# A change to a kernel

A Trainium2 kernel in Tile. Each change is traced through the code before it is run; then its result is given, and at the end why.

## The inputs

From the reference program:

~~~python
D_MODEL = 2048
BATCH = 1
SEQ = 256
DEPTH = 1
HEAD_DIM = 128
N_ATTN_HEADS = 8
ATTN_WIDTH = N_ATTN_HEADS * HEAD_DIM
CONV_CHANNELS = D_MODEL - ATTN_WIDTH
CONV_GROUPS = 8
MIX_WIDTH = ATTN_WIDTH + CONV_CHANNELS
IN_COLS = 3 * ATTN_WIDTH + 2 * CONV_CHANNELS
MOBA_BLOCK = 256
MOBA_TOPK = 3
Q_CHUNK = 64
CONV_WIDTH = 31
D_FF = 4 * D_MODEL
RMS_EPS = 1e-6
LN_EPS = 1e-5
kernel_name = 'hybrid_moba_conformer_layer'
_drawn_inputs = setup_inputs
def setup_inputs(seed: int = 0) -> dict:
    key = jax.random.key(seed)
    ks = jax.random.split(key, 14)
    f32 = jnp.float32
    def nrm(k, shape, scale):
        return jax.random.normal(k, shape, f32) * scale
    def gain(k, shape):
        return 1.0 + 0.02 * jax.random.normal(k, shape, f32)
    return {
        'x': nrm(ks[0], (BATCH, SEQ, D_MODEL), 1.0),
        'g_mix_pre': gain(ks[1], (DEPTH, D_MODEL)),
        'w_in': nrm(ks[2], (DEPTH, D_MODEL, IN_COLS), D_MODEL ** -0.5),
        'b_glu': nrm(ks[3], (DEPTH, 2 * CONV_CHANNELS), 0.02),
        'w_dw': nrm(ks[4], (DEPTH, CONV_WIDTH, CONV_CHANNELS), CONV_WIDTH ** -0.5),
        'b_dw': nrm(ks[5], (DEPTH, CONV_CHANNELS), 0.02),
        'ln_conv_g': gain(ks[6], (DEPTH, CONV_CHANNELS)),
        'ln_conv_b': nrm(ks[7], (DEPTH, CONV_CHANNELS), 0.02),
        'w_out': nrm(ks[8], (DEPTH, MIX_WIDTH, D_MODEL), MIX_WIDTH ** -0.5),
        'g_mix_post': gain(ks[9], (DEPTH, D_MODEL)),
        'g_ffn_pre': gain(ks[10], (DEPTH, D_MODEL)),
        'w_ff1': nrm(ks[11], (DEPTH, D_MODEL, D_FF), D_MODEL ** -0.5),
        'w_ff2': nrm(ks[12], (DEPTH, D_FF, D_MODEL), D_FF ** -0.5),
        'g_ffn_post': gain(ks[13], (DEPTH, D_MODEL)),
    }
def setup_inputs(seed=0):
    import zlib
    import numpy as np
    out = dict(_drawn_inputs(seed))
    spreads = {}
    factors = {'g_mix_pre': 3.007,
     'b_glu': 3.7,
     'ln_conv_g': 12.554,
     'ln_conv_b': 13.633,
     'g_mix_post': 3.733,
     'g_ffn_pre': 13.565,
     'g_ffn_post': 17.232,
     'b_dw': 5.899}
    for name, (base, spread) in spreads.items():
        noise = np.random.default_rng([zlib.crc32(name.encode()), seed]).standard_normal(out[name].shape)
        drawn = base * np.exp(spread * noise) if base else spread * noise
        out[name] = __import__('jax').numpy.asarray(drawn.astype(out[name].dtype))
    for name, factor in factors.items():
        out[name] = (out[name] * factor).astype(out[name].dtype)
    return out
~~~

## The kernel

This version passes the check below.

~~~python
from collections import deque
from contextlib import ExitStack
from functools import partial
import concourse.bass as bass
import concourse.tile as tile
from concourse import mybir
from concourse.masks import make_identity
from concourse._compat import with_exitstack
F32 = mybir.dt.float32
F32R = mybir.dt.float32r
BF16 = mybir.dt.bfloat16
AF = mybir.ActivationFunctionType
ALU = mybir.AluOpType
AX = mybir.AxisListType
P = 128
S = 256
NT = S // P
D = 2048
KD = D // P
AW = 1024
NH = 8
HD = 128
CC = 1024
GC = CC // P
CW = 31
PAD = CW - 1
FF = 8192
G = 512
CH = 1024
RMS_EPS = 1e-6
LN_EPS = 1e-5
MASKED = -1e36
@with_exitstack
def tile_hybrid_layer(
    ctx: ExitStack,
    tc: tile.TileContext,
    x: bass.AP,
    xt: bass.AP,
    vecs: bass.AP,
    weights: bass.AP,
    g_mix_post: bass.AP,
    g_ffn_post: bass.AP,
    out: bass.AP,
):
    nc = tc.nc
    x2, out2 = x[0], out[0]
    const = ctx.enter_context(tc.tile_pool(name="const", bufs=1))
    wpool = ctx.enter_context(tc.tile_pool(name="wpool", bufs=1))
    apool = ctx.enter_context(tc.tile_pool(name="apool", bufs=1))
    stat = ctx.enter_context(tc.tile_pool(name="stat", bufs=2))
    pmain = ctx.enter_context(tc.tile_pool(name="pmain", bufs=2, space=bass.MemoryType.PSUM))
    paux = ctx.enter_context(tc.tile_pool(name="paux", bufs=4, space=bass.MemoryType.PSUM))
    ones = const.tile([P, P], F32, name="ones")
    nc.vector.memset(ones, 1.0)
    eps4 = const.tile([P, 1], F32, name="eps4")
    nc.vector.memset(eps4, 4.0 * RMS_EPS)
    warm = const.tile([P, 1], F32, name="warm")
    nc.scalar.activation(warm, eps4, AF.Sigmoid)
    ph2 = None
    def aux(name):
        return paux.tile([P, G], F32, tag="aux", name=name)
    for _ in range(WARM):
        nc.tensor.matmul(aux("warm")[:, :P], ones, ones, start=True, stop=True)
    def acc():
        return pmain.tile([P, 2, G], F32, tag="mm", name="mm")
    due = {}
    fillers = deque()
    rate, credit = [RATE[0]], [0]
    clock = [0]
    def later(n, fn, *args):
        due.setdefault(clock[0] + n, deque()).append((fn, args))
    def tick():
        clock[0] += 1
        for fn, args in due.pop(clock[0], ()):
            fn(*args)
        credit[0] = min(credit[0] + rate[0], len(fillers))
        while credit[0] >= 1:
            credit[0] -= 1
            fillers.popleft()()
    low_engines = [(nc.vector,)]
    chunks = [0]
    words = [0]
    def load_raw(nk, width):
        n = nk * width
        chunk, at = divmod(words[0], CH)
        words[0] += n
        raw = wpool.tile([P, CH], F32, tag="raw", name="raw", bufs=RAW_BUFS)
        tc.keep_in_program_order(nc.sync.dma_start(raw[:, :n], weights[chunk, :, at:at + n]))
        return raw[:, :n]
    def load_w(nk, width):
        n = nk * width
        def view(t):
            return t[:, :n].rearrange("p (k c) -> p k c", k=nk)
        raw = load_raw(nk, width)
        hi = wpool.tile([P, CH], F32R, tag="whi", name="whi", bufs=SPLIT_BUFS)
        lo = wpool.tile([P, CH], F32R, tag="wlo", name="wlo", bufs=SPLIT_BUFS)
        nc.scalar.activation(hi[:, :n], raw, AF.Copy)
        chunks[0] += 1
        low_engines[0][chunks[0] % len(low_engines[0])].tensor_sub(lo[:, :n], raw, hi[:, :n].bitcast(F32))
        return view(hi), view(lo)
    def mm_rows(ps, a, ak, t, wh, wl, nk, first, last, pin=False):
        tok = slice(t * P, (t + 1) * P)
        for j in range(nk):
            h, l = a[:, ak + j, 0, tok], a[:, ak + j, 1, tok]
            m = nc.tensor.matmul(ps, h, wh[:, j, :], start=first and j == 0, stop=False)
            if pin and j == 0:
                tc.keep_in_program_order(m)
            nc.tensor.matmul(ps, h, wl[:, j, :], start=False, stop=False)
            nc.tensor.matmul(ps, l, wh[:, j, :], start=False, stop=last and j == nk - 1)
    def group_rows(a, ak0, nk, stagger=0, on_first=None, during=(), on_half=None):
        ps = acc()
        pt = [ps[:, t, :] for t in range(NT)]
        if on_half:
            pt[1] = [aux("half")[:, :S] for _ in range(2)]
        elif stagger:
            pt[1] = acc()[:, 1, :]
        def second(half, ak, wh, wl, first, last):
            cs = slice(half * S, (half + 1) * S)
            mm_rows(pt[1][half], a, ak, 1, wh[:, :, cs], wl[:, :, cs], 2, first, last)
        held = []
        for k in range(0, nk, 2):
            wh, wl = load_w(2, G)
            first, last = k == 0, k == nk - 2
            mm_rows(pt[0], a, ak0 + k, 0, wh, wl, 2, first, last)
            if k >= nk - 2 * stagger:
                held.append((ak0 + k, wh, wl, first, last))
            elif on_half:
                for half in range(2):
                    second(half, ak0 + k, wh, wl, first, last)
            else:
                mm_rows(pt[1], a, ak0 + k, 1, wh, wl, 2, first, last)
            if not (last and held):
                tick()
        if held:
            on_first(pt[0])
        if on_half:
            for half in range(2):
                for args in held:
                    second(half, *args)
                on_half(half, pt[1][half])
        elif held:
            for n, (ak, wh, wl, first, last) in enumerate(held):
                mm_rows(pt[1], a, ak, 1, wh, wl, 2, first, last, pin=True)
                if n < len(during):
                    during[n]()
                tick()
        return pt[1] if stagger else ps
    def mm_cols(ps, a, ak, wh, wl, nk, first, last, tok=slice(0, S), low=True, pin=False):
        for j in range(nk):
            for b in range(2):
                o = ps[:, b, :].rearrange("p (h s) -> p h s", h=2)
                cs = slice(b * P, (b + 1) * P)
                st, en = first and j == 0, last and j == nk - 1
                def with_low():
                    if low:
                        nc.tensor.matmul(o[:, 0, :], wl[:, j, cs], a[:, ak + j, 0, :],
                                         start=False, stop=False)
                if en:
                    with_low()
                m = nc.tensor.matmul(o[:, :, tok], wh[:, j, cs], a[:, ak + j, :, tok], start=st, stop=en)
                if pin and j == 0 and b == 0:
                    tc.keep_in_program_order(m)
                if not en:
                    with_low()
    def group_cols(a):
        ps = acc()
        for c in range(KD // 4):
            mm_cols(ps, a, 4 * c, *load_w(4, 2 * P), 4, c == 0, c == KD // 4 - 1)
            tick()
        return ps
    def mm_words(ps, a, ak, nk, first, last):
        w = load_raw(nk, 2 * P).rearrange("p (k c) -> p k c", k=nk)
        for j in range(nk):
            for b in range(2):
                nc.tensor.matmul(ps[:, b, :S], w[:, j, b * P:(b + 1) * P], a[:, ak + j, :],
                                 start=first and j == 0, stop=last and j == nk - 1)
    def group_words(a):
        ps = acc()
        for c in range(KD // 4):
            mm_words(ps, a, 4 * c, 4, c == 0, c == KD // 4 - 1)
            tick()
        return ps[:, :, :S]
    def first_cols(a, during, done):
        ps, held = (acc(), acc()), []
        per = KD // 4
        for n in range(2 * per):
            g, c = divmod(n, per)
            args = (ps[g], a, 4 * c, *load_w(4, 2 * P), 4, c == 0, c == per - 1)
            if n < len(during):
                mm_cols(*args[:-1], False, tok=slice(0, P), low=False)
                during[n]()
                held.append(args)
            if n < len(during) - 1:
                continue
            for args in (held if n < len(during) else (args,)):
                if n < len(during):
                    mm_cols(*args[:-2], False, args[-1], tok=slice(P, S), pin=True)
                else:
                    mm_cols(*args)
                if args[0] is ps[0] and args[-1]:
                    done(ps[0])
                tick()
        return ps[1]
    def merged(pool, ps, z=None, scale=1.0):
        tb = pool.tile([P, 2, S], F32, tag="tb", name="tb", bufs=2)
        nc.scalar.activation(tb, ps[:, :, S:], AF.Copy, scale=scale)
        if z is None:
            z = pool.tile([P, 2, S], F32, tag="z", name="z", bufs=4 if pool is ph2 else 2)
        nc.vector.scalar_tensor_tensor(z, ps[:, :, :S], scale, tb, op0=ALU.mult, op1=ALU.add)
        return z
    def over(a, n):
        return a[:, None, :].to_broadcast([P, n, S])
    def rsqrt_row(ss, prev4, name):
        v4 = stat.tile([P, 1], F32, name=f"v4_{name}")
        nc.vector.tensor_scalar(v4, ss, -4.0 / D, prev4, op0=ALU.mult, op1=ALU.subtract)
        y = stat.tile([P, 1], F32, name=f"y_{name}")
        nc.scalar.activation(y, ss, AF.Sqrt, scale=4.0 / D, bias=prev4)
        nc.vector.reciprocal(y, y)
        t = stat.tile([P, 1], F32, name=f"t_{name}")
        nc.vector.tensor_scalar(t, v4, y, y, op0=ALU.mult, op1=ALU.mult)
        r = stat.tile([P, 1], F32, name=f"r_{name}")
        nc.vector.tensor_scalar(r, t, 3.0, y, op0=ALU.add, op1=ALU.mult)
        return r
    def sums_before(cols, n, name):
        s = stat.tile([P, 1], F32, name=f"sb_{name}")
        nc.vector.reduce_sum(s, cols[:, :n], axis=AX.X)
        p4 = stat.tile([P, 1], F32, name=f"p4_{name}")
        nc.vector.tensor_scalar(p4, s, 4.0 / D, 4.0 * RMS_EPS, op0=ALU.mult, op1=ALU.add)
        return p4
    def square_sum(dst, src):
        junk = stat.tile([P, G], BF16, name="junk", bufs=1)
        nc.scalar.activation(junk[:, :src.shape[-1]], src, AF.Square, accum_out=dst)
    def token_rows(rs, dst):
        p = aux("prow")
        for t in range(NT):
            nc.tensor.transpose(p[:, t * P:(t + 1) * P], rs[t].to_broadcast([P, P]), ident)
        nc.vector.tensor_copy(dst, p[:, :S])
    cols = const.tile([P, NVEC], F32, name="cols")
    ident = const.tile([P, P], F32, name="ident")
    make_identity(nc, ident)
    def col(name, j):
        return cols[:, VEC_AT[name] + j:VEC_AT[name] + j + 1]
    def tap_col(g, k):
        return col("taps", g * CW + k)
    last_hi = [None]
    def high(dst, kb, src, gain, tok):
        last_hi[0] = nc.scalar.activation(dst[:, kb, 0, tok], src, AF.Copy, scale=gain)
    def low(dst, kb, src, gain, tok):
        nc.vector.scalar_tensor_tensor(dst[:, kb, 1, tok], src, gain,
                                       dst[:, kb, 0, tok].bitcast(F32),
                                       op0=ALU.mult, op1=ALU.subtract)
    xa = apool.tile([P, KD, 2, S], F32R, tag="a", name="xa")
    p1 = ExitStack()
    ph1 = p1.enter_context(tc.tile_pool(name="ph1", bufs=1))
    xg = ph1.tile([P, KD, S], F32, tag="ma", name="xg")
    def x_piece(k0, nk):
        at, to = KD + k0 * S if k0 else 0, KD + (k0 + nk) * S
        tc.keep_in_program_order(nc.sync.dma_start(xraw[:, at:to], xt[:, at:to]))
        v = xraw[:, to - nk * S:to].rearrange("p (k s) -> p k s", k=nk)
        for j in range(nk):
            nc.vector.tensor_scalar_mul(xg[:, k0 + j, :], v[:, j, :], xraw[:, k0 + j:k0 + j + 1])
        sq = ph1.tile([P, 4, S], F32, tag=("v", "pT")[k0 // 4 % 2], name="xsq", bufs=2)
        nc.gpsimd.tensor_mul(sq[:, :nk, :], v, v)
        n = nk
        while n > 1:
            n //= 2
            nc.gpsimd.tensor_add(sq[:, :n, :], sq[:, :n, :], sq[:, n:2 * n, :])
        if k0:
            nc.gpsimd.tensor_add(totx, totx, sq[:, 0, :])
        else:
            nc.gpsimd.tensor_copy(totx, sq[:, 0, :])
    Rx = const.tile([P, S], F32, name="Rx")
    r_x = []
    def lnt(name):
        return ph1.tile([P, S], F32, tag="lnt", name=name, bufs=4)
    totx = lnt("totx")
    def x_columns():
        p = aux("pss")
        for t in range(NT):
            nc.tensor.matmul(p[:, t:t + 1], totx[:, t * P:(t + 1) * P], ones[:, :1], start=True, stop=True)
        for t in range(NT):
            ss = stat.tile([P, 1], F32, name="ssx")
            nc.vector.tensor_copy(ss, p[:, t:t + 1])
            r_x.append(rsqrt_row(ss, eps4, f"x{t}"))
    dist = const.tile([P, 3 * P], F32, name="dist")
    def distances():
        for n, at in ((1, 0), (2, P)):
            tc.keep_in_program_order(
                nc.gpsimd.iota(dist[:, at:at + n * P], pattern=[[1, n * P]], base=-at,
                               channel_multiplier=-1, allow_small_or_imprecise_dtypes=True))
        dmask = ph1.tile([P, 3 * P], F32, tag="sc", name="dmask", bufs=2)
        nc.gpsimd.tensor_scalar(dmask, dist, 0.0, MASKED, op0=ALU.is_gt, op1=ALU.mult)
        nc.gpsimd.tensor_add(dist, dist, dmask)
    def first_groups():
        ps = (acc(), acc())
        z = [ph1.tile([P, 2, S], F32, tag="z", name="z", bufs=2) for _ in range(2)]
        k = 0
        for nk in FIRST:
            x_piece(k, nk)
            for g in range(2):
                mm_words(ps[g], xg, k, nk, k == 0, k + nk == KD)
                tick()
                if k + nk == KD:
                    nc.scalar.activation(z[g], ps[g][:, :, :S], AF.Copy)
            k += nk
        return z
    def split(dst, kb, n, src):
        hi = dst[:, kb:kb + n, 0, :]
        nc.scalar.activation(hi, src, AF.Copy)
        nc.vector.tensor_sub(dst[:, kb:kb + n, 1, :], src, hi.bitcast(F32))
    def split_x():
        token_rows(r_x, Rx)
        for k in range(0, KD, 4):
            xn = ph1.tile([P, 4, S], F32, tag="v", name="xn", bufs=2)
            nc.vector.tensor_mul(xn, xg[:, k:k + 4, :], over(Rx, 4))
            split(xa, k, 4, xn)
    def tap_work(g):
        yp = []
        def first():
            yp.append(aux("yp").rearrange("p (b s) -> p b s", b=2))
            for b in range(2):
                nc.scalar.activation(yp[0][:, b, :], hpad[:, g + b, :S], AF.Identity,
                                     scale=tap_col(g + b, 0), bias=col("bdw", g + b))
        def tap(b, k):
            nc.vector.scalar_tensor_tensor(yp[0][:, b, :], hpad[:, g + b, k:k + S], tap_col(g + b, k),
                                           yp[0][:, b, :], op0=ALU.mult, op1=ALU.add)
        def done():
            nc.scalar.activation(y[:, g:g + 2, :], yp[0], AF.Copy)
        fillers.insert(max(0, len(fillers) - AHEAD), first)
        fillers.extend(partial(tap, b, k) for b in range(2) for k in range(1, CW))
        fillers.append(done)
    def gate_out(z, g):
        sig = ph1.tile([P, 2, S], F32, tag="sig", name="sig")
        for b in range(2):
            nc.scalar.activation(sig[:, b, :], z[:, b, :], AF.Sigmoid, bias=col("bglu", GC + g + b))
        return sig
    def value_out(z, g, sig):
        for b in range(2):
            nc.vector.scalar_tensor_tensor(hpad[:, g + b, PAD:], z[:, b, :], col("bglu", g + b),
                                           sig[:, b, :], op0=ALU.add, op1=ALU.mult)
        tap_work(g)
    def glu(zg, zv, g):
        for z in (zg, zv):
            nc.gpsimd.tensor_mul(z, z, over(Rx, 2))
        value_out(zv, g, gate_out(zg, g))
    xraw = apool.tile([P, GC * (2 * S + PAD)], F32, tag="yx", name="xraw")
    zg, zv = first_groups()
    tc.keep_in_program_order(nc.sync.dma_start(cols, vecs))
    x_columns()
    later(1, split_x)
    distances()
    yx = apool.tile([P, GC * (2 * S + PAD)], F32, tag="yx", name="yx")
    hpad = yx[:, :GC * (S + PAD)].rearrange("p (g s) -> p g s", g=GC)
    y = yx[:, GC * (S + PAD):].rearrange("p (g s) -> p g s", g=GC)
    nc.gpsimd.memset(hpad[:, :, :PAD], 0.0)
    later(2, glu, zg, zv, 0)
    ps = group_words(xg)
    z = ph1.tile([P, 2, S], F32, tag="z", name="z", bufs=2)
    nc.vector.tensor_mul(z, ps, over(Rx, 2))
    low_engines[0], rate[0] = (nc.gpsimd,), RATE[1]
    for i in range(1, 4):
        sig = gate_out(z if i == 1 else merged(ph1, group_cols(xa)), 2 * i)
        value_out(merged(ph1, group_cols(xa)), 2 * i, sig)
    low_engines[0], rate[0] = (nc.vector, nc.gpsimd), RATE[2]
    def head_cols(ps, scale, tag):
        return merged(ph1, ps, ph1.tile([P, 2, S], F32, tag=tag, name=tag), scale)
    def scores(pair, qT, kT, pT):
        sc = ph1.tile([P, 2, 3 * P], F32, tag="sc", name="sc", bufs=2)
        mx = stat.tile([P, 2, 2], F32, name="mx")
        sm = stat.tile([P, 2, 2], F32, name="sm")
        for h in range(2):
            p = aux("psc")
            nc.tensor.matmul(p[:, :P], qT[:, h, :P], kT[:, h, :P], start=True, stop=True)
            nc.tensor.matmul(p[:, P:3 * P], qT[:, h, P:], kT[:, h, :], start=True, stop=True)
            slope = 2.0 ** (-8.0 * (2 * pair + h + 1) / NH)
            nc.vector.scalar_tensor_tensor(sc[:, h, :], dist, slope, p[:, :3 * P],
                                           op0=ALU.mult, op1=ALU.add)
        nc.vector.reduce_max(mx[:, :, 0], sc[:, :, :P], axis=AX.X)
        nc.vector.reduce_max(mx[:, :, 1], sc[:, :, P:], axis=AX.X)
        nc.vector.tensor_scalar_mul(mx, mx, -1.0)
        parts = [(h, t, sc[:, h, :P] if t == 0 else sc[:, h, P:]) for h in range(2) for t in range(NT)]
        for h, t, s in parts:
            nc.scalar.activation(s, s, AF.Exp, bias=mx[:, h, t:t + 1], accum_out=sm[:, h, t:t + 1])
        nc.vector.reciprocal(sm, sm)
        for h, t, s in parts:
            nc.vector.tensor_scalar_mul(s, s, sm[:, h, t:t + 1])
        later(3, weights_t, sc, pT)
    def weights_t(sc, pT):
        for h in range(2):
            p = aux("ppt")
            for j in range(3):
                nc.tensor.transpose(p[:, j * P:(j + 1) * P], sc[:, h, j * P:(j + 1) * P], ident)
            nc.scalar.activation(pT[:, h, :], p[:, :3 * P], AF.Copy)
    def values(half, pTs, v):
        for b in range(2):
            p = aux("pav").rearrange("p (j s) -> p j s", j=2)
            for j in range(2):
                h = 2 * b + j
                hs = slice(h * HD, (h + 1) * HD)
                nc.tensor.matmul(p[:, j, :], v[:, 0, hs], pTs[b][:, j, :2 * P], start=True, stop=False)
                nc.tensor.matmul(p[:, j, P:], v[:, 1, hs], pTs[b][:, j, 2 * P:], start=False, stop=True)
            split(ma, 4 * half + 2 * b, 2, p)
    def channel_mean(src, name):
        tot = lnt(f"tot_{name}")
        nc.vector.reduce_sum(tot, src.rearrange("p g s -> p s g"), axis=AX.X)
        p = aux(f"pm_{name}")
        nc.tensor.matmul(p[:, :S], ones, tot, start=True, stop=True)
        return p[:, :S]
    ysq = hpad[:, :, :S]
    def ln_1():
        mu = lnt("mu")
        nc.vector.tensor_scalar_mul(mu, channel_mean(y, "mu"), 1.0 / CC)
        nc.vector.tensor_sub(y, y, over(mu, GC))
        nc.scalar.activation(ysq, y, AF.Square)
    def ln_2():
        var = channel_mean(ysq, "var")
        v1 = lnt("v1")
        nc.vector.tensor_scalar(v1, var, 1.0 / CC, LN_EPS, op0=ALU.mult, op1=ALU.add)
        rs = lnt("rs")
        nc.scalar.activation(rs, v1, AF.Sqrt)
        nc.vector.reciprocal(rs, rs)
        tn = lnt("tn")
        nc.vector.tensor_mul(tn, rs, rs)
        nc.vector.tensor_mul(tn, tn, v1)
        nc.vector.tensor_scalar(tn, tn, -0.5, 1.5, op0=ALU.mult, op1=ALU.add)
        nc.vector.tensor_mul(rs, rs, tn)
        nc.vector.tensor_mul(y, y, over(rs, GC))
        for g in range(GC):
            last = nc.scalar.activation(ysq[:, g, :], y[:, g, :], AF.Silu,
                                        bias=col("lnb", g), scale=col("lng", g))
        with tc.issue_after(last.ins):
            nc.scalar.activation(warm, eps4, AF.Sqrt)
        for b in range(4):
            split(ma, GC + 2 * b, 2, ysq[:, 2 * b:2 * b + 2, :])
    def ln_when_ready():
        if fillers:
            later(1, ln_when_ready)
        else:
            low_engines[0] = (nc.vector,)
            ln_1()
            later(4, ln_2)
    ma = ph1.tile([P, KD, 2, S], F32R, tag="ma", name="ma")
    for half in range(2):
        pTs = []
        for b in range(2):
            qT = head_cols(group_cols(xa), HD ** -0.5, "qT")
            kT = head_cols(group_cols(xa), 1.0, "kT")
            pT = ph1.tile([P, 2, 3 * P], F32, tag="pT", name="pT", bufs=2)
            pTs.append(pT)
            later(3, scores, 2 * half + b, qT, kT, pT)
        if half:
            later(1, ln_when_ready)
        ps = group_rows(xa, 0, KD)
        v = ph1.tile([P, NT, G], F32, tag="v", name="v", bufs=2)
        nc.scalar.activation(v, ps, AF.Copy)
        later(1, values, half, pTs, v)
    gains = [ph1.tile([P, G], F32, tag=tag, name="gains") for tag in ("qT", "kT", "sig")]
    gains.append(ph1.tile([P, G], F32, tag="z", name="gains", bufs=2))
    for n in range(4):
        nc.gpsimd.dma_start(gains[n], g_mix_post[:, n * G:(n + 1) * G].to_broadcast([P, G]))
    part = []
    for c in range(3):
        ps = group_rows(ma, 0, NH)
        pc = ph1.tile([P, NT, G], F32, tag="v" if c < 2 else "pT", name="part", bufs=2)
        nc.scalar.activation(pc, ps, AF.Copy)
        part.append(pc)
    mg = ph1.tile([P, NT, G], F32, tag="pT", name="mg", bufs=2)
    xs = apool.tile([P, NT, D], F32, tag="yx", name="xs")
    nc.gpsimd.dma_start(xs, x2.rearrange("(t p) d -> p t d", p=P))
    ssq = [stat.tile([P, 4], F32, name=f"ssq{t}") for t in range(NT)]
    for c in range(3):
        ps = group_rows(ma, NH, GC)
        pc = part[c]
        nc.vector.tensor_add(pc, ps, pc)
        for t in range(NT):
            square_sum(ssq[t][:, c:c + 1], pc[:, t, :])
            nc.gpsimd.tensor_mul(pc[:, t, :], pc[:, t, :], gains[c])
    part.append(mg)
    p4m = [None] * NT
    ha = apool.tile([P, KD, 2, S], F32R, tag="a", name="ha")
    r_f = [None] * NT
    def mix_scale(t, ps):
        square_sum(ssq[t][:, 3:4], ps)
        r = rsqrt_row(ssq[t][:, 3:4], p4m[t], f"m{t}")
        for c in range(3):
            hidden(t, r, c)
        tc.keep_in_program_order(nc.vector.tensor_mul(mg[:, t, :], ps, gains[3]))
        hidden(t, r, 3)
    def hidden(t, r, c):
        hs = xs[:, t, c * G:(c + 1) * G]
        nc.vector.scalar_tensor_tensor(hs, part[c][:, t, :], r, hs, op0=ALU.mult, op1=ALU.add)
    def hidden_t(t, c):
        tok = slice(t * P, (t + 1) * P)
        pt = aux("pt")
        blocks = [(kb, pt[:, j * P:(j + 1) * P], col("gffn", kb))
                  for j, kb in enumerate(range(4 * c, 4 * c + 4))]
        for kb, src, gain in blocks:
            nc.tensor.transpose(src, xs[:, t, kb * P:(kb + 1) * P], ident)
        for kb, src, gain in blocks:
            high(ha, kb, src, gain, tok)
        for kb, src, gain in blocks:
            low(ha, kb, src, gain, tok)
    def hidden_scale(t):
        ss = stat.tile([P, 4], F32, name="ssh")
        with tc.issue_after(last_hi[0].ins):
            for c in range(4):
                square_sum(ss[:, c:c + 1], xs[:, t, c * G:(c + 1) * G])
        tot = stat.tile([P, 1], F32, name="toth")
        nc.vector.reduce_sum(tot, ss, axis=AX.X)
        r_f[t] = rsqrt_row(tot, eps4, f"h{t}")
    def before_last():
        for t in range(NT):
            p4m[t] = sums_before(ssq[t], 3, f"m{t}")
    later(2, before_last)
    def turned(t, *cs):
        return lambda: [hidden_t(t, c) for c in cs]
    ps1 = group_rows(ma, 0, KD, stagger=HOLD, on_first=lambda ps: mix_scale(0, ps),
                     during=[turned(0, *cs) for cs in TURN_FIRST])
    with tc.high_priority():
        mix_scale(1, ps1)
    Rf = const.tile([P, S], F32, name="Rf")
    NQ = 4
    QF = FF // NQ
    KQ = QF // P
    ssf = [stat.tile([P, 5], F32, name=f"ssf{t}") for t in range(NT)]
    p4f = [None] * NT
    def relu_squared(z, ua, kb):
        t = ph2.tile([P, 2, S], F32, name="rl", bufs=2)
        nc.vector.scalar_tensor_tensor(t, z, 0.0, over(Rf, 2), op0=ALU.max, op1=ALU.mult)
        nc.scalar.activation(ua[:, kb:kb + 2, 0, :], t, AF.Square)
        nc.gpsimd.tensor_mul(t, t, t)
        nc.vector.tensor_sub(ua[:, kb:kb + 2, 1, :], t, ua[:, kb:kb + 2, 0, :].bitcast(F32))
    low_engines[0] = (nc.gpsimd,)
    clock_1 = clock[0]
    later(5, hidden_scale, 0)
    later(6, hidden_scale, 1)
    later(8, token_rows, r_f, Rf)
    ps_first = []
    def first_done(ps):
        nonlocal ph2, gbc_ffn, fp
        p1.close()
        ph2 = ctx.enter_context(tc.tile_pool(name="ph2", bufs=1))
        gbc_ffn = ph2.tile([P, D], F32, name="gbc_ffn")
        nc.gpsimd.dma_start(gbc_ffn, g_ffn_post.to_broadcast([P, D]))
        fp = ph2.tile([P, NT, D], F32, name="fp")
        ps_first.append(merged(ph2, ps))
    gbc_ffn = fp = None
    ps_b = first_cols(ha, [turned(1, *cs) for cs in TURN_SECOND], first_done)
    ps_first.append(merged(ph2, ps_b))
    low_engines[0] = (nc.vector,)
    def out_part(t, ps, at, n, i):
        fc = fp[:, t, at:at + n]
        nc.vector.tensor_add(fc, ps, fc)
        square_sum(ssf[t][:, i:i + 1], fc)
        nc.gpsimd.tensor_mul(fc, fc, gbc_ffn[:, at:at + n])
    def out_scale(t, i):
        r = rsqrt_row(ssf[t][:, i:i + 1], p4f[t], f"f{t}")
        for a, b in OUT:
            cs = slice(a, b)
            nc.vector.scalar_tensor_tensor(fp[:, t, cs], fp[:, t, cs], r, xs[:, t, cs],
                                           op0=ALU.mult, op1=ALU.add)
            nc.sync.dma_start(out2[t * P:(t + 1) * P, cs], fp[:, t, cs])
    def before_out(t, n):
        p4f[t] = sums_before(ssf[t], n, f"f{t}")
    def out_first(ps):
        out_part(0, ps, 3 * G, G, 3)
        out_scale(0, 3)
    def out_half(half, ps):
        out_part(1, ps, 3 * G + half * S, S, 3 + half)
        if half:
            out_scale(1, 4)
        else:
            before_out(1, 4)
    for q in range(NQ):
        ua = ph2.tile([P, KQ, 2, S], F32R, tag="ua", name="ua")
        for c in range(QF // (2 * P)):
            if q or c > 2:
                relu_squared(merged(ph2, group_cols(ha)), ua, 2 * c)
                continue
            z = ps_first[c] if c < 2 else merged(ph2, group_cols(ha))
            later(max(1, clock_1 + AFTER_SCALE[c] - clock[0]), relu_squared, z, ua, 2 * c)
        for c in range(4):
            end = q == NQ - 1
            fc = fp[:, :, c * G:(c + 1) * G]
            if end and c == 3:
                later(1, before_out, 0, 3)
                group_rows(ua, 0, KQ, stagger=HOLD, on_first=out_first, on_half=out_half)
                continue
            ps = group_rows(ua, 0, KQ)
            if q == 0:
                nc.scalar.activation(fc, ps, AF.Copy)
                continue
            nc.vector.tensor_add(fc, ps, fc)
            if end:
                for t in range(NT):
                    square_sum(ssf[t][:, c:c + 1], fc[:, t, :])
                    nc.gpsimd.tensor_mul(fc[:, t, :], fc[:, t, :], gbc_ffn[:, c * G:(c + 1) * G])
WARM = 6
RAW_BUFS = 4
SPLIT_BUFS = 7
FIRST = (1, 1, 2, 2, 2, 2, 2, 2, 2)
RATE = (2, 5.5, 3)
AHEAD = 8
HOLD = 6
TURN_FIRST = ((), (0,), (1,), (2,), (3,))
TURN_SECOND = ((), (), (), (0,), (1,), (2, 3))
AFTER_SCALE = (9, 10, 13)
OUT = ((0, 256), (256, 512), (512, 1024), (1024, 1536), (1536, 1792), (1792, 2048))
_VECS = (("gffn", KD), ("bglu", 2 * GC), ("bdw", GC), ("lng", GC), ("lnb", GC),
         ("taps", GC * CW))
VEC_AT = {n: sum(c for _, c in _VECS[:i]) for i, (n, _) in enumerate(_VECS)}
NVEC = sum(c for _, c in _VECS)
def _layout(i):
    import numpy as np
    def block(w, k0, nk, c0, width):
        n = CH // width
        b = w[k0 * P:(k0 + nk) * P, c0:c0 + width].reshape(nk // n, n, P, width)
        return b.transpose(0, 2, 1, 3).reshape(nk // n, P, CH)
    w_in, w_out, w_ff1, w_ff2 = (np.asarray(i[n])[0] for n in ("w_in", "w_out", "w_ff1", "w_ff2"))
    W = 2 * P
    b = []
    cs = [slice(3 * AW + s * CC, 3 * AW + s * CC + W) for s in (1, 0)]
    at, first = 0, []
    for nk in FIRST:
        for c in cs:
            rows = w_in[at * P:(at + nk) * P, c].reshape(nk, P, W)
            first.append(rows.transpose(1, 0, 2).reshape(P, nk * W))
        at += nk
    b.append(np.concatenate(first, axis=1).reshape(P, -1, CH).transpose(1, 0, 2))
    for g in range(1, 4):
        b += [block(w_in, 0, KD, 3 * AW + CC + g * W, W), block(w_in, 0, KD, 3 * AW + g * W, W)]
    for h in range(2):
        for p in range(2):
            b += [block(w_in, 0, KD, s * AW + h * G + p * W, W) for s in range(2)]
        b.append(block(w_in, 0, KD, 2 * AW + h * G, G))
    b += [block(w_out, k0, NH, c * G, G) for k0 in (0, NH) for c in range(3)]
    b.append(block(w_out, 0, KD, 3 * G, G))
    for q in range(4):
        b += [block(w_ff1, 0, KD, q * D + c * W, W) for c in range(D // W)]
        b += [block(w_ff2, q * KD, KD, c * G, G) for c in range(4)]
    def columns(v):
        return np.asarray(v).reshape(-1, P).T
    taps = np.asarray(i["w_dw"])[0].reshape(CW, GC, P).transpose(2, 1, 0).reshape(P, GC * CW)
    vecs = [columns(i[n]) for n in ("g_ffn_pre", "b_glu", "b_dw", "ln_conv_g", "ln_conv_b")]
    x = np.asarray(i["x"])
    return {
        "x": x,
        "xt": np.concatenate([columns(i["g_mix_pre"]),
                              x[0].T.reshape(KD, P, S).transpose(1, 0, 2).reshape(P, KD * S)], axis=1),
        "vecs": np.concatenate(vecs + [taps], axis=1),
        "weights": np.concatenate(b),
        "g_mix_post": np.asarray(i["g_mix_post"]),
        "g_ffn_post": np.asarray(i["g_ffn_post"]),
    }
def kernel(**inputs):
    import numpy as _np
    import concourse.bacc as _bacc
    import concourse.tile as _tile
    from concourse import mybir as _mybir
    from concourse.bass_utils import run_bass_kernel_spmd as _run
    nc = _bacc.Bacc("TRN2", target_bir_lowering=False, num_devices=1)
    arrays, args = {}, []
    for name, a in _layout(inputs).items():
        a = _np.ascontiguousarray(a)
        arrays[f"in_{name}_dram"] = a
        args.append(nc.dram_tensor(f"in_{name}_dram", a.shape, _mybir.dt.from_np(a.dtype),
                                   kind="ExternalInput").ap())
    args.append(nc.dram_tensor("out_0_dram", (1, S, D), F32, kind="ExternalOutput").ap())
    with _tile.TileContext(nc, schedule_with_timeline_sim=True) as tc:
        tile_hybrid_layer(tc, *args)
    r = _run(nc, [arrays], core_ids=[0])
    return r.results[0]["out_0_dram"]
~~~

## The check

Each version is built for the chip and then run in the instruction-level simulator with its race detector on. The run must end, and the outputs must be finite and agree with the reference within bounds. A version can fail by a data race, a semaphore race, a deadlock, NaN or inf, wrong values, a read of memory that it has not written, or a refusal by the build. The simulator fills memory that was never written with NaN and refuses most reads of bytes that still belong to an earlier tile. Tile gives a tile its slot at its first write; tiles of one tag take their slots in the order in which the code first writes them, while other ready work may be reordered; a deadlock over slots is found when the kernel is built.

## Change 1, to the kernel above

~~~diff
--- before.py
+++ after.py
@@ -147,21 +147,20 @@
         return pt[1] if stagger else ps
     def mm_cols(ps, a, ak, wh, wl, nk, first, last, tok=slice(0, S), low=True, pin=False):
         for j in range(nk):
-            for b in range(2):
+            st, en = first and j == 0, last and j == nk - 1
+            def with_high(b):
                 o = ps[:, b, :].rearrange("p (h s) -> p h s", h=2)
-                cs = slice(b * P, (b + 1) * P)
-                st, en = first and j == 0, last and j == nk - 1
-                def with_low():
-                    if low:
-                        nc.tensor.matmul(o[:, 0, :], wl[:, j, cs], a[:, ak + j, 0, :],
-                                         start=False, stop=False)
-                if en:
-                    with_low()
-                m = nc.tensor.matmul(o[:, :, tok], wh[:, j, cs], a[:, ak + j, :, tok], start=st, stop=en)
+                m = nc.tensor.matmul(o[:, :, tok], wh[:, j, b * P:(b + 1) * P], a[:, ak + j, :, tok],
+                                     start=st, stop=en)
                 if pin and j == 0 and b == 0:
                     tc.keep_in_program_order(m)
-                if not en:
-                    with_low()
+            def with_low(b):
+                if low:
+                    nc.tensor.matmul(ps[:, b, :S], wl[:, j, b * P:(b + 1) * P], a[:, ak + j, 0, :],
+                                     start=False, stop=False)
+            for fn in ((with_low, with_high) if en else (with_high, with_low)):
+                fn(0)
+                fn(1)
     def group_cols(a):
         ps = acc()
         for c in range(KD // 4):
@@ -353,7 +352,7 @@
     hpad = yx[:, :GC * (S + PAD)].rearrange("p (g s) -> p g s", g=GC)
     y = yx[:, GC * (S + PAD):].rearrange("p (g s) -> p g s", g=GC)
     nc.gpsimd.memset(hpad[:, :, :PAD], 0.0)
-    later(2, glu, zg, zv, 0)
+    later(4, glu, zg, zv, 0)
     ps = group_words(xg)
     z = ph1.tile([P, 2, S], F32, tag="z", name="z", bufs=2)
     nc.vector.tensor_mul(z, ps, over(Rx, 2))
@@ -361,7 +360,7 @@
     for i in range(1, 4):
         sig = gate_out(z if i == 1 else merged(ph1, group_cols(xa)), 2 * i)
         value_out(merged(ph1, group_cols(xa)), 2 * i, sig)
-    low_engines[0], rate[0] = (nc.vector, nc.gpsimd), RATE[2]
+    low_engines[0], rate[0] = (nc.vector, nc.gpsimd, nc.gpsimd), RATE[2]
     def head_cols(ps, scale, tag):
         return merged(ph1, ps, ph1.tile([P, 2, S], F32, tag=tag, name=tag), scale)
     def scores(pair, qT, kT, pT):
@@ -383,7 +382,7 @@
             nc.scalar.activation(s, s, AF.Exp, bias=mx[:, h, t:t + 1], accum_out=sm[:, h, t:t + 1])
         nc.vector.reciprocal(sm, sm)
         for h, t, s in parts:
-            nc.vector.tensor_scalar_mul(s, s, sm[:, h, t:t + 1])
+            nc.scalar.activation(s, s, AF.Copy, scale=sm[:, h, t:t + 1])
         later(3, weights_t, sc, pT)
     def weights_t(sc, pT):
         for h in range(2):
@@ -599,7 +598,7 @@
 RAW_BUFS = 4
 SPLIT_BUFS = 7
 FIRST = (1, 1, 2, 2, 2, 2, 2, 2, 2)
-RATE = (2, 5.5, 3)
+RATE = (2, 5, 3)
 AHEAD = 8
 HOLD = 6
 TURN_FIRST = ((), (0,), (1,), (2,), (3,))
~~~

### Trace

1. The diff, hunk by hunk.
 - `mm_cols`: per `j`, the order changes from b0 high, b0 low, b1 high, b1 low to b0 high, b1 high, b0 low, b1 low (lows first when `en`). It touches the "mm" PSUM tile, both banks, and `whi`, `wlo`, `a`.
 - `later(4, glu, ...)` instead of 2: `z` tag (2 slots), `sig`, `hpad`, the fillers.
 - `low_engines` in the attention part becomes (vector, gpsimd, gpsimd): `wlo` writers.
 - Softmax normalisation moves from VectorE to ScalarE with `scale=sm[...]`: `sc` tag, `sm`.
 - `RATE[1]` goes from 5.5 to 5: the filler count per tick, so tap ordering.

2. `mm_cols`, accumulation flags. The tile is [P, 2, 512] fp32, 4 KiB, so `ps[:, b, :]` is exactly one 2 KiB bank. Does each bank still open with a start over all columns? First chunk, j=0: `st` true, `en` false (nk=4). Order: high b0 with start over 512 columns in bank 0, high b1 with start in bank 1, then low b0 and low b1 into columns 0..255 with start=False. The Trainium skill's PSUM page says a first matmul clears bits over its own 2 KiB bank and quadrants only, so b1's start leaves bank 0 alone. Middle j: high, high, low, low, all accumulating. Last chunk j=3: `en` true, low b0, low b1, then high b0, high b1 with stop=True. The stop is last in each bank. `st` and `en` never coincide, since KD//4 = 4 chunks of 4.

3. Is `ps[:, b, :S]` the same region as `o[:, 0, :]`? `o` splits 512 into h=2, s=256; h=0 is columns 0..255. Same. Closures: `with_high` and `with_low` are called inside the same iteration of `j`, so `st`, `en`, `j` are current. `m` is local to `with_high`.

4. `first_cols` variants. With tok=slice(0,P), low=False: `with_low` does nothing, highs b0 and b1 run with start at j=0 of c=0, writing columns 0..127 and 256..383. len(during)=6, so n = 0..5: n=0..3 is ps[0] c=0..3, n=4,5 is ps[1] c=0,1. `mm_cols(*args[:-1], False, ...)` forces last False. At n=5, the held list runs with `args[:-2], False, args[-1]`, tok=slice(P,S), pin=True: highs write columns 128..255 and 384..511 with start=False. Their bits were cleared by the earlier start on that bank, so the first write overwrites. The lows are the concern: at first j, high covers columns 128..255 and low covers 0..255 afterwards; columns 0..127 hold sums, 128..255 hold the just-written high. Order high before low per bank keeps this. For ps[0], c=3, j=3: low then high, the stop on tok P..S. That stop covers only the second half of tokens; that was so in the printed earlier order too, and the skill says `last_mm` has no effect. The simulator's group tracking sees the same final instruction per bank. Pin: j==0, b==0 in `with_high`, with `en` false there, so the pinned high is issued first. Unchanged.

5. `held` weights: 6 chunks held with SPLIT_BUFS 7; reorder within a chunk does not change tile counts. No slot effect.

6. `later(4, glu, zg, zv, 0)`. Do the `z` slots deadlock? Tag `z` has bufs 2: zg and zv, written by `first_groups`, fill both. The next z is `z = ph1.tile(...)` first written by `nc.vector.tensor_mul(z, ps, over(Rx, 2))` after `group_words(xg)`. That needs zg or zv released, and with glu traced before it, glu does not wait behind it. `group_words` ticks KD//4 = 4 times. `later(4)` registered at clock c fires at c+4, which is the fourth tick, inside `group_words` after its last `mm_words`. So glu is traced before the tensor_mul. Five would have been too late; four is exactly enough.

7. Does Rx precede glu? `later(1, split_x)` is registered at clock c: `distances()` and the tile calls do not tick, so it fires at c+1 and `token_rows` writes Rx there. glu at c+4 reads Rx after. In `glu`, `gate_out` writes `sig`; `value_out` writes `hpad` from PAD on; `tap_work(0)` extends fillers. At the fourth tick credit is computed after the due calls: min(0+2, 62) = 2, so first and one tap run after hpad is written. Traced order is producer first.

8. `sig` has the pool's default bufs=1. glu's sig is read by `value_out` in glu before `gate_out(z, 2)` writes the next. Its second reader order holds. Does the gpsimd multiply of z contend on anything? zg and zv are SBUF; legal.

9. Filler totals with later glu and RATE 5. Each group adds 1+60+1 = 62. `first` is inserted at len-8 from the end, so the "yp" aux tile of the next group opens before the last 8 of the previous. Aux has 4 slots; group g's yp is held until its `done`. During i=1..3: rate set to 5 after group_words. i=1: value group_cols, 4 ticks, 20 fillers (62-2=60, 40 left), then value_out(2) adds 62: 102. i=2: gate and value, 8 ticks, 40: 62 left; +62 = 124. i=3: 84; +62 = 146. Formerly 5.5 and an earlier start left fewer. In attention rate 3: each group_cols 4 ticks, group_rows 8. Half 0: 16+8 = 24 ticks, 72; 74 left. Half 1: 16 ticks 48, 26 left; then `later(1, ln_when_ready)` with 8 ticks in group_rows, 24, 2 left; the following part groups (NH/2=4 ticks each) drain it at the first tick.

10. Then `ln_when_ready` reruns each tick; due calls come before fillers, so ln_1 fires at the second tick of part group c=0, ln_2 four ticks later, tick 2 of group c=1. `ma` blocks GC.. are read from the c=3 set, after 12 ticks. ln_2's writes are traced at tick 6, before. `xs` shares tag "yx" with bufs 1... `xs` is first written by the DMA after three groups; y and hpad's last traced use is ln_2 at tick 6. Closed. `lnt` has 4 slots: totx, tot_mu, mu, tot_var, v1, rs, tn; totx is freed long before; v1 takes tot_mu's or totx's successor; order unaltered.

11. Do aux slots cycle? Two yp at most open together (overlap of 8 fillers), leaving two for psc, ppt, pav, pm, which are released in their own functions. An open yp needs VectorE taps traced in order and the ScalarE copy in `done`. Slowing the rate extends yp lifetimes, but ln_1's `aux` runs after fillers are empty. `values(1)` fires at the first tick of the c=0 part, still with at most one yp. `part` at tag "v" and "pT": c<2 takes v slots, read by values at tick 1; c=2 takes pT, whose readers are values(1). Closed.

12. AHEAD crossing: `fillers.insert(len-8, first)` with 40 left puts first inside the earlier group's taps; its reads of hpad[g..] were written by the preceding value_out lines. Fine.

13. low_engines of three: gpsimd `tensor_sub(lo, raw, hi.bitcast(F32))` is all SBUF, used already as (nc.gpsimd,) earlier. Index chunks%3 is in range. `ln_when_ready` resets it.

14. Softmax: `activation(s, s, AF.Copy, scale=sm[:, h, t:t+1])`, a [P,1] fp32 SBUF scale; `high` uses AF.Copy with a column scale already. The in-place element-wise write has equal access patterns. sm is written by VectorE reciprocal after Exp's accum_out; Tile adds the waits. sm tag has 2 bufs; its last reader moves to ACT, traced in the same call before weights_t at +3. `scores` at +3 after registration and weights_t at +3 keep pT order.

15. Forecast: no failure is traced. The riskiest access is the new z write against glu's two z slots, closed by `group_words` making exactly four ticks before `nc.vector.tensor_mul(z, ps, over(Rx, 2))`. Numerics are the same sums.

Verdict before the run: it passes the check (chance of passing: 88 in 100).

### Result

The version passed the check. It also gave the right result on a Trainium2 chip.

## Why change 1 passed

A near version deadlocked:

~~~text
DeadlockException: Deadlock detected!
Tile xs_2587 (needed by I-2588, InstDMACopy from kernel.py::468) is waiting for a slot of tag 'yx' of pool 'apool' (bufs=1); all of that tag's slots are held by yx_302.
Tile z_365 (needed by I-366, InstTensorTensor from kernel.py::358) is waiting for a slot of tag 'z' (without tag= or offset=, a tile's tag is its name) of pool 'ph1' (bufs=2); all of that tag's slots are held by z_108, z_109.
Tile mm_494 (needed by I-501, InstMatmult from kernel.py::153) is waiting for a slot of tag 'mm' (without tag= or offset=, a tile's tag is its name) of pool 'pmain' (bufs=2); all of that tag's slots are held by mm_304, mm_370.
[cut]
~~~

From that version to this one:

~~~diff
--- before.py
+++ after.py
@@ -353,5 +353,5 @@
     y = yx[:, GC * (S + PAD):].rearrange("p (g s) -> p g s", g=GC)
     nc.gpsimd.memset(hpad[:, :, :PAD], 0.0)
-    later(5, glu, zg, zv, 0)
+    later(4, glu, zg, zv, 0)
     ps = group_words(xg)
     z = ph1.tile([P, 2, S], F32, tag="z", name="z", bufs=2)
~~~

The easiest place to break is the `z` tag: `bufs=2`, both slots filled by `zg` and `zv` in `first_groups`. The third `z` is first written by `nc.vector.tensor_mul(z, ps, over(Rx, 2))`, so the reads of `zg` and `zv` must not depend on it or on anything that waits for it. `later(4, glu, zg, zv, 0)` keeps this: `group_words` ticks KD//4 = 4 times, and the fourth tick runs `glu` before that multiply.

With `later(5, ...)`, `glu` runs at the next tick, inside the following `group_cols(xa)`. The message names the blocked write: `z_365` waits while "all of that tag's slots are held by z_108, z_109".

Late tracing likely becomes a cycle through `sig`, which has one slot: `gate_out(z, ...)` would then write `sig` before `glu` does. The first `sig` needs the new `z`, `glu`'s `sig` needs the first one's slot, and the new `z` needs `glu`'s reads of `zg` or `zv`, which write or follow that second `sig`. The printed part of the message shows no `sig` line. The waits for `mm` and `yx` likely follow from this one.

The deciding rule, slot release against first writes in code order, comes from the check's statement and the message. The near version gave no program; this one was also right on the chip.

The trace in hindsight. Step 6 decided it: four ticks, `glu` on the fourth, and "Five would have been too late", which the near version's deadlock confirms. It does not follow the cycle through `sig`; step 8 checks the order of `sig` only for the passing delay.

Step 10, "read from the c=3 set": both loops are `for c in range(3)`, so no c=3 exists there. Blocks from GC on are first read at c=0 of the second loop, after 3 × 4 = 12 ticks; its conclusion stands.

Recounted, step 9's 60, 40, 102, 124, 146, 74, 26 and 2 hold, as does `ln_2` at tick 6. The run settles the doubts over reordered matmuls, the in-place ScalarE scaling and the longer-lived `yp` tiles for this version.

To carry over. When a delayed call that reads the old tiles of a full tag is moved, count the ticks up to the next first write in that tag, and check whether the call would then also queue behind that new tile through a one-slot tag such as `sig`.
